# A change to a kernel

A Trainium2 kernel in raw Bass. Each change is traced through the code before it is run; then its result is given, and at the end why.

## The inputs

From the reference program:

~~~python
D_MODEL = 1024
BATCH = 1
SEQ = 256
DEPTH = 2
N_MIXERS = 3
N_ATTN_LAYERS = len(range(0, DEPTH, N_MIXERS))
N_CONV_LAYERS = len(range(1, DEPTH, N_MIXERS))
N_SGU_LAYERS = len(range(2, DEPTH, N_MIXERS))
ATTN_HEADS = 8
ATTN_HEAD_DIM = D_MODEL // (2 * ATTN_HEADS)
Q_BLOCK = 128
REL_BUCKETS = 32
REL_MAX_DIST = 128
CONV_WIDTH = 3
SGU_CHUNK = 128
SGU_GROUPS = 8
SGU_GROUP_DIM = D_MODEL // SGU_GROUPS
PEER_HEADS = 8
PEER_NKEYS = 128
PEER_EXPERTS = PEER_NKEYS * PEER_NKEYS
PEER_KEY_DIM = 256
PEER_HALF = PEER_KEY_DIM // 2
PEER_TOPK = 16
PEER_TOKEN_BLOCK = 128
EPS = 1e-6
kernel_name = "hybrid_diffattn_shortconv_gmlp_peer"
F32 = jnp.float32
_drawn_inputs = setup_inputs
def setup_inputs(seed: int = 0) -> dict:
    key = jax.random.key(seed)
    ks = iter(jax.random.split(key, 32))
    D = D_MODEL
    NA, NC, NS = N_ATTN_LAYERS, N_CONV_LAYERS, N_SGU_LAYERS
    DH = ATTN_HEAD_DIM
    def nrm(shape, scale):
        return jax.random.normal(next(ks), shape, F32) * scale
    return {
        "x": nrm((BATCH, SEQ, D), 1.0),
        "rel_bias": nrm((REL_BUCKETS, ATTN_HEADS), 0.5),
        "norm_mix": 1.0 + nrm((DEPTH, D), 0.02),
        "norm_ffn": 1.0 + nrm((DEPTH, D), 0.02),
        "attn_w_qkv": nrm((NA, D, 3 * D), D ** -0.5),
        "attn_q_gain": 1.0 + nrm((NA, DH), 0.02),
        "attn_k_gain": 1.0 + nrm((NA, DH), 0.02),
        "attn_lam_q1": nrm((NA, DH), 0.1),
        "attn_lam_k1": nrm((NA, DH), 0.1),
        "attn_lam_q2": nrm((NA, DH), 0.1),
        "attn_lam_k2": nrm((NA, DH), 0.1),
        "attn_sub_gain": 1.0 + nrm((NA, 2 * DH), 0.02),
        "attn_w_o": nrm((NA, D, D), D ** -0.5),
        "conv_w_in": nrm((NC, D, 3 * D), D ** -0.5),
        "conv_w": nrm((NC, CONV_WIDTH, D), CONV_WIDTH ** -0.5),
        "conv_w_out": nrm((NC, D, D), D ** -0.5),
        "sgu_w_in": nrm((NS, D, 2 * D), D ** -0.5),
        "sgu_v_gain": 1.0 + nrm((NS, D), 0.02),
        "sgu_w_s": nrm((NS, SGU_GROUPS, SGU_CHUNK, SGU_CHUNK), SGU_CHUNK ** -0.5),
        "sgu_b_s": 1.0 + nrm((NS, SGU_GROUPS, SGU_CHUNK), 0.02),
        "sgu_w_out": nrm((NS, D, D), D ** -0.5),
        "peer_w_q": nrm((DEPTH, D, PEER_HEADS * PEER_KEY_DIM), D ** -0.5),
        "peer_keys": nrm((DEPTH, PEER_HEADS, 2, PEER_NKEYS, PEER_HALF), PEER_HALF ** -0.5),
        "peer_u": nrm((DEPTH, PEER_EXPERTS, D), D ** -0.5),
        "peer_v": nrm((DEPTH, PEER_EXPERTS, D), 0.25),
    }
def setup_inputs(seed=0):
    import zlib
    import numpy as np
    out = dict(_drawn_inputs(seed))
    spreads = {}
    factors = {'attn_lam_q2': 2.799, 'attn_lam_k2': 5.201, 'attn_lam_k1': 2.87}
    for name, (base, spread) in spreads.items():
        noise = np.random.default_rng([zlib.crc32(name.encode()), seed]).standard_normal(out[name].shape)
        drawn = base * np.exp(spread * noise) if base else spread * noise
        out[name] = __import__('jax').numpy.asarray(drawn.astype(out[name].dtype))
    for name, factor in factors.items():
        out[name] = (out[name] * factor).astype(out[name].dtype)
    return out
~~~

## The kernel

This version passes the check below. Parts that the changes do not touch are left out, as marked.

~~~python
import math
from contextlib import ExitStack
import numpy as np
import concourse.bass as bass
from concourse import mybir
F32 = mybir.dt.float32
U32 = mybir.dt.uint32
ALU = mybir.AluOpType
ACT = mybir.ActivationFunctionType
AX = mybir.AxisListType
P = 128
D = 1024
SEQ = 256
DEPTH = 2
# ... lines 15 to 19 left out
PH = 8
TOPK = 16
NKEYS = 128
EXPERTS = NKEYS * NKEYS
SLOTS = PH * TOPK
RING = 8
SPLIT = 2
WINDOWS = DEPTH * (SEQ // P)
ALL = WINDOWS * SLOTS
CHUNK = 512
EPS = 1e-6
LAM_INIT = 0.8 - 0.6 * math.exp(-0.3 * 0)
LOW = -3.0e38
MASKED = -1.0e30
def bucket_of_distance():
    dist = P + np.arange(P)[:, None] - np.arange(SEQ)[None, :]
    n = np.maximum(dist, 0)
    exact = BUCKETS // 2
    nf = np.maximum(n, 1).astype(np.float32)
    large = exact + (np.log(nf / exact) / math.log(MAX_DIST / exact) * (BUCKETS - exact)).astype(np.int32)
    row = np.where(n < exact, n, np.minimum(large, BUCKETS - 1))
    return np.where(dist < 0, BUCKETS, row)
CONSTS = {}
for _name, _size in (("ident", P), ("iota", TOPK), ("gain_mix", DEPTH * KT), ("gain_ffn", DEPTH * KT), ("qk_gain", 2),
                     ("sub_gain", 1), ("taps", 3 * KT), ("lam", 4 * DH)):
    CONSTS[_name] = (sum(size for _, size in CONSTS.values()), _size)
CONST_COLUMNS = sum(size for _, size in CONSTS.values())
def steady_of(n):
    start = (n - 1) * SLOTS
    return {name: start + at for name, at in AT[n].items()}
AT = (
    {},
    dict(q0=12, k0=28, q1=31, k1=58,
         logits0=30, bias0=31, max0=35, exp0=36, diff0=40, turn0=43, values0=47,
         logits1=60, bias1=61, max1=65, exp1=66, diff1=71, turn1=74, values1=78,
         norm0=58, norm1=80, gain=54, y0=62, y1=86, out00=72, out10=83, out01=88, out11=92, h0=92, f0=94, h1=96, f1=98, scale=97,
# ... lines 56 to 62 stand in the diff
)
SECOND_HEAD = 0
FIRST_NORM = 8
LATE_RANK_PROJECT = {1: 0, 2: 34, 3: 59}
# ... lines 67 to 73 stand in the diff
          (3, "in", 1), (3, "in", 2), (3, "in", 3), (3, "in", 5), (3, "out", 0), (3, "out", 1), (3, "wq", 1), (3, "wq", 2), (3, "wq", 3)}
PARTS = 2
DEEP = KT // PARTS
WARM = 3
def chunk_of(n, what, c):
    return QUERY_ORDER[n][c] if what == "wq" and n in QUERY_ORDER else c
def pieces(n, c):
    return RANK_PIECES.get((n, c), 1)
def ranked_at(n, c):
    if (n, c) in RANK_AT:
        return RANK_AT[n, c]
# ... lines 85 to 90 stand in the diff
        self.number = {}
    def begin(self, key):
        self.number[key] = len(self.number)
    def bank(self, key):
        return self.banks[self.number[key] % 2]
    def read_sem(self, key):
        return self.read[self.number[key] % 2]
    def written_sem(self, key):
        return self.written[self.number[key] % 2]
    def times(self, key):
        return self.number[key] // 2
def along(sides, slot):
    for side in sides:
        while side["due"] is not None and side["due"] <= slot:
            side["due"] = next(side["steps"], None)
def begun(*steps):
    return [{"steps": s, "due": 0} for s in steps]
def build(nc, consts, x_rows, x_cols, bias_rows, ffn_rows, w_qkv, w_o, conv_w_in, conv_w_out, peer_w_q, peer_keys, peer_uv, out):
    with ExitStack() as ctx:
        def sb(name, shape, dt=F32):
            return ctx.enter_context(nc.sbuf_tensor(name, shape, dt))
        def psum(name):
            return ctx.enter_context(nc.psum_tensor(name, [P, 512], F32))
        def sem(name):
            return ctx.enter_context(nc.semaphore(name))
        h = sb("h", [P, 2, D])
# ... lines 117 to 127 left out
        ring = sb("ring", [P, RING, 2 * D])
        stream = sb("stream", [P, KT * CHUNK])
        kept = sb("kept", [P, 2, KT * CHUNK])
        work = sb("work", [P, 5 * D])
        rows, scratch, kept_work = work[:, 0:3 * D], work[:, 3 * D:], work[:, D:]
        rows1 = sb("rows1", [P, 2 * D])
        spare = sb("spare", [P, KT * CHUNK])
        vrows = spare[:, 0:2 * D].rearrange("p (b d) -> p b d", b=2)
        bias = spare[:, 2 * D:].rearrange("p (h k) -> p h k", h=HEADS)
        kT = sb("kT", [P, HEADS * SEQ + 16])
        qTa = sb("qTa", [P, HEADS, P])
        yT = qTa
        xTm = [xf[:, b, :].rearrange("p (k t) -> p k t", k=KT) for b in range(2)]
        ex = rows[:, D:3 * D].rearrange("p (i k) -> p i k", i=8)
        attn = scratch[:, 0:D].rearrange("p (i k) -> p i k", i=4)
        aT = scratch[:, D:2 * D].rearrange("p (b i q) -> p b i q", b=2, i=4)
        zT = kT[:, 0:KT * (P + 2)].rearrange("p (c t) -> p c t", c=KT)
        kTh = kT[:, 0:HEADS * SEQ].rearrange("p (b h t) -> p b h t", b=2, h=HEADS)
        qT = sb("qT", [P, 4, P])
        keysT = sb("keysT", [P, 2 * PH, NKEYS])
        score = sb("score", [P, 2, 4, NKEYS])
        pick = sb("pick", [P, 4 * TOPK, TOPK])
        cand = pick[:, 0:2 * TOPK, :].rearrange("p (j a) c -> p j a c", j=2)
        top = sb("top", [P, PH, TOPK])
        top_i = sb("top_i", [P, PH, TOPK], U32)
        top_f = sb("top_f", [P, PH, TOPK])
# ... lines 154 to 159 stand in the diff
        pos_f = sb("pos_f", [P, 2, 2, TOPK])
        row_f = sb("row_f", [P, 2, 2, TOPK])
        idx_f = sb("idx_f", [P, 2, TOPK])
        idx = sb("idx", [P, 2 * SLOTS], U32)
        gates = sb("gates", [P, 2 * SLOTS])
        idx_last = sb("idx_last", [P, 2, SPLIT], U32)
        stat = sb("stat", [P, 8])
        total = sb("total", [P, 1])
        root = sb("root", [P, 8])
        root_t = sb("root_t", [P, 8])
        scale_mix = sb("scale_mix", [P, WINDOWS])
        scale_ffn = sb("scale_ffn", [P, WINDOWS])
        mx = sb("mx", [P, 2, 8])
        sums = sb("sums", [P, 2, 8])
        lam_s = sb("lam_s", [P, 2])
        neg_lam = sb("neg_lam", [P, 1])
        gains = sb("gains", [P, 2])
        dots = sb("dots", [P, RING])
        gelu = sb("gelu", [P, RING])
        weight = sb("weight", [P, RING])
        diag = sb("diag", [P, RING, P])
        acc = [psum("acc0"), psum("acc1")]
        def pool_of(name, banks=None):
            return Pool(banks or [psum(f"{name}0"), psum(f"{name}1")], [sem(f"{name}_written{i}") for i in range(2)],
                        [sem(f"{name}_read{i}") for i in range(2)])
        pp, tt, ss, ff = pool_of("pp"), pool_of("tt"), pool_of("ss"), pool_of("ff", acc)
# ... lines 186 to 194 left out
        slices_in = sem("slices_in")
        w_first_in = [sem(f"w_first_in{i}") for i in range(4)]
        w_second_in = sem("w_second_in")
        warm_ready = sem("warm_ready")
        part_in = [sem(f"part_in{i}") for i in range(PARTS)]
        part_used = sem("part_used")
        v_first_used = sem("v_first_used")
        x_scaled = sem("x_scaled")
        x1_scaled = sem("x1_scaled")
        f_column_copied = sem("f_column_copied")
        mix_scaled = sem("mix_scaled")
        ffn_scaled = sem("ffn_scaled")
        h_ready = sem("h_ready")
        h_finished = sem("h_finished")
        gains_made = sem("gains_made")
        lam_sum = sem("lam_sum")
        lam_exp = sem("lam_exp")
        q_normed = sem("q_normed")
        k_normed = sem("k_normed")
        logit_max = sem("logit_max")
        exps = sem("exps")
        attn_ready = sem("attn_ready")
        y_ready = sem("y_ready")
        yT_ready = sem("yT_ready")
        z_ready = sem("z_ready")
        score_used = sem("score_used")
# ... lines 221 to 226 stand in the diff
        gelu_done = sem("gelu_done")
        weight_ready = sem("weight_ready")
        diag_ready = sem("diag_ready")
        v_used = sem("v_used")
        acc_read = sem("acc_read")
        out_done = sem("out_done")
        dve_step = sem("dve_step")
        out_dram = out.rearrange("a (b p) d -> (a b) p d", p=P)
        uv_dram = peer_uv.rearrange("l e d -> (l e) d")
        half_dram = peer_uv.rearrange("l e (s d) -> (l e s) d", s=2)
        in_dram = [w_qkv[0], conv_w_in[0]]
        out_w_dram = [w_o[0], conv_w_out[0]]
        STREAM = 0
        places = {STREAM: stream[:, :], 6: spare[:, :], 7: kept[:, 0, :], 8: kept[:, 1, :], 9: kept_work, 10: ring[:, 6:8, :].rearrange("p r d -> p (r d)")}
        HOLES, SLICES = 11, 12
        later_keys = kT[:, HEADS * P:HEADS * SEQ]
        holes = [(yT[:, 0:4, :].rearrange("p k t -> p (k t)"), 0, 1), (yT[:, 4:KT, :].rearrange("p k t -> p (k t)"), 1, 1),
                 (later_keys, 2, 2), (rows1[:, CHUNK:4 * CHUNK], 4, 3), (vrows[:, 1, CHUNK:2 * CHUNK], 7, 1)]
        slices = [(rows1[:, CHUNK:4 * CHUNK], 0, 3), (kT[:, KT * (P + 2):KT * (P + 2) + 2 * CHUNK], 3, 2), (rows[:, CHUNK:2 * CHUNK], 5, 1),
                  (kept_slice[:, :], 6, 1), (score[:, 1, :, :].rearrange("p j k -> p (j k)"), 7, 1)]
        scattered = {place: [part[:, i * CHUNK:(i + 1) * CHUNK] for part, _, count in parts for i in range(count)]
                     for place, parts in ((HOLES, holes), (SLICES, slices))}
        for i in range(4):
            places[2 + i] = ring[:, 2 * i:2 * i + 2, :].rearrange("p r d -> p (r d)")
        loads = [(0, "in", 0, 4), (0, "in", 2, 5), (0, "in", 1, STREAM), (0, "in", 3, 3), (0, "in", 4, 2), (0, "in", 5, 7),
                 (0, "out", 0, 8), (0, "out", 1, STREAM), (0, "wq", 0, 5), (1, "in", 2, HOLES), (1, "in", 1, 9), (0, "wq", 1, STREAM)]
# ... lines 253 to 261 left out
        row_of = [FIRST_ROWS[s % RING] if s < SLOTS else LATER_ROWS[(s - SLOTS) % len(LATER_ROWS)] for s in range(ALL)]
# ... lines 263 to 306 left out
        def _(pe):
# ... lines 308 to 330 left out
            def project_part(pool, n, what, c, src, ks, columns=slice(0, CHUNK), part=""):
                width = columns.stop - columns.start
                key = (n, what + part, c)
# ... lines 334 to 390 left out
            def turn_queries(n, c, part="", js=range(2)):
                copied(pe, pp, (n, "wq" + part, c))
                transpose4((n, "qt" + part, c), tiles(query_rows(n, c), 2 * js[0], 2 * len(js)))
            def score_keys(n, c, part="", js=range(2)):
                pe.wait_ge(keys_in, 16 * (n // 2 + 1))
                copied(pe, tt, (n, "qt" + part, c))
                key = (n, "score" + part, c)
# ... lines 398 to 477 left out
            def rank(n, c, at):
                if n and c == 0:
                    for half in range(2):
                        yield at + HALF * half
                        copied(pe, tt, (n, "f", half))
                        yield from project(pp, n, "wq", c, xT, at + HALF * half, range(HALF * half, HALF * (half + 1)))
# ... lines 484 to 511 left out
            def output(n):
                at = steady_of(n)
                for half in range(2):
                    for c in range(2):
                        yield at[f"out{c}{half}"]
                        if c == 0 and n == 1:
                            copied(pe, tt, (1, "y", half))
                        elif c == 0:
                            pe.wait_ge(yT_ready, 2 * (n - 2) + half + 1)
                        yield from project(pp, n, "out", c, yT, at[f"out{c}{half}"], range(HALF * half, HALF * (half + 1)))
# ... lines 522 to 528 left out
            def gated_input(n):
# ... lines 530 to 533 left out
                for i, c in enumerate(in_order(n)):
                    for half in range(2):
                        yield at[f"in{c}"] + HALF * half
                        if i == 0:
                            copied(pe, tt, (n, "x", half))
                        yield from project(pp, n, "in", c, xTm[n % 2], at[f"in{c}"] + HALF * half, range(HALF * half, HALF * (half + 1)))
# ... lines 540 to 549 left out
            def add_expert(s):
                n, k = divmod(s, SLOTS)
# ... lines 552 to 557 left out
                for half in range(2):
                    if n and k == 0:
                        pe.wait_ge(acc_read, 2 * (n - 1) + half + 1)
                    mm = nc.tensor.matmul(acc[half][:, :], diag[:, s % RING, :], row[:, D + half * 512:D + (half + 1) * 512],
                                          start=(k == 0), stop=(k == SLOTS - 1))
                    if s == ALL - 1 and half == 0:
# ... lines 564 to 566 left out
            sides = begun(late(1), late_input(2), turn_late("q", 0), late_input(1), turn_late("k", 0), attention(0), late_input(5),
                          turn_late("q", 1), late(2), late_input(3), turn_late("k", 1), late(3), turn_mixed(0), attention(1), turn_mixed(1),
                          output(1), turn_output(1), *(experts(1, c) for c in range(4)))
            for n in (2, 3):
                sides += begun(gated_input(n), turn_gated(n), output(n), turn_output(n), *(experts(n, c) for c in range(4)))
            for s in range(ALL):
                if s > 1:
                    add_expert(s - 2)
                along(sides, s)
# ... lines 576 to 578 left out
        def _(sp):
# ... lines 580 to 597 left out
            def load_stream(n, what, c, before, previous):
                size = DEEP * CHUNK
                for part in range(PARTS):
                    if previous is not None and part < PARTS - 1:
                        sp.wait_ge(part_used, (PARTS - 1) * (before - 1) + part + 1)
                    elif previous is not None:
                        written(sp, pp, last_reader(*previous))
                    sp.dma_start(stream[:, part * size:(part + 1) * size],
                                 matrix_of(n, what, c)[:, part * size:(part + 1) * size]).then_inc(part_in[part], 16)
            def load_holes(parts, columns):
                for part, k, count in parts:
                    sp.dma_start(part, columns[:, k * CHUNK:(k + count) * CHUNK]).then_inc(holes_in, 16)
            def load_slices(columns):
                sp.wait_ge(score_used, 8)
                written(sp, tt, (1, "qt", 3))
                for part, k, count in slices:
                    sp.dma_start(part, columns[:, k * CHUNK:(k + count) * CHUNK]).then_inc(slices_in, 16)
# ... lines 615 to 619 left out
                elif place == HOLES:
                    load_holes(holes[2:], matrix_of(n, what, c))
                elif place == SLICES:
                    load_slices(matrix_of(n, what, c))
                elif (n, what, c) not in ((0, "in", 0), (0, "in", 2)):
                    if place == 9:
                        sp.wait_ge(y_ready, 2 if n == 1 else 4)
                    elif place in previous:
                        written(sp, pp, last_reader(*previous[place]))
                    elif place == 6:
                        sp.wait_ge(logit_max, 4)
                        written(sp, values_pool(1), (1, "values", 1))
                    elif place == 10:
                        sp.wait_ge(v_used, max(s for s in range(ALL) if row_of[s] in (6, 7)) + 1)
                    sp.dma_start(places[place], matrix_of(n, what, c)).then_inc(w_in[place], 16)
                if (n, what, c) == (0, "wq", 1):
                    written(sp, pp, (0, "out", 1))
                    load_holes(holes[0:2], matrix_of(1, "in", 2))
                previous[place] = n, what, c
            for b in range(2):
                for c in range(2 - b):
                    sp.wait_ge(h_finished, 2 * (2 + b) + c + 1)
                    sp.dma_start(out_dram[b][:, c * CHUNK:(c + 1) * CHUNK], h[:, b, c * CHUNK:(c + 1) * CHUNK]).then_inc(out_done, 16)
            sp.wait_ge(out_done, 64)
        @block.gpsimd
        def _(pool):
# ... lines 646 to 651 stand in the diff
                    if s < 2:
                        pool.wait_ge(idx_ready, s + 1)
                    elif s == TOPK // 2:
                        pool.wait_ge(idx_ready, 3)
                    elif k % TOPK == 0:
                        pool.wait_ge(idx_ready, s // TOPK + 3)
                    if s < RING:
                        if ring_at(s) < 2:
                            written(pool, ff, (1, "in", 4))
                        elif ring_at(s) < 4:
                            written(pool, pp, (0, "in", 3))
                        elif ring_at(s) < 6:
                            written(pool, ff, (1, "in", 0))
                        else:
                            written(pool, pp, (0, "wqb", 0))
                    else:
                        pool.wait_ge(v_used, row_before[s] + 1)
                    dst, landed, _ = slot(s)
                    at = s % (2 * SLOTS)
                    if s < ALL - SPLIT:
                        nc.gpsimd.indirect_dma_start(dst, None, uv_dram, bass.IndirectOffsetOnAxis(idx[:, at:at + 1], 0)).then_inc(landed, 16)
# ... lines 673 to 678 stand in the diff
                nc.gpsimd.indirect_dma_start(dst[:, D:], None, half_dram, bass.IndirectOffsetOnAxis(idx_last[:, 1, last:last + 1], 0)).then_inc(v_last_in[s - ALL], 16)
        @block.scalar
        def _(act):
            def copy(pool, key, dst, scale=1.0):
                written(act, pool, key)
                width = 1
                for size in dst.shape[1:]:
                    width *= size
                src = pool.bank(key)[:, 0:width]
                if len(dst.shape) == 3:
                    src = src.rearrange("p (a c) -> p a c", a=dst.shape[1])
                nc.scalar.activation(dst, src, ACT.Copy, scale=scale).then_inc(pool.read_sem(key), 1)
            def copy_scaled(key, dst, columns):
                written(act, tt, key)
                for j in range(4):
                    ins = nc.scalar.activation(dst[:, j, :], tt.bank(key)[:, j * P:(j + 1) * P], ACT.Copy, scale=columns[:, j:j + 1])
                    if j < 3 and key[0:2] == (0, "f"):
                        ins.then_inc(f_column_copied, 1)
                ins.then_inc(tt.read_sem(key), 1)
            def copy_in(pool, n, c):
                if n < 2:
                    dst = mixed_rows(n, c) if c < 4 else vrows[:, n, (c - 4) * CHUNK:(c - 3) * CHUNK]
                else:
                    dst = rows[:, 0:CHUNK]
                act.wait_ge(mix_scaled, n + 1)
                copy(pool, (n, "in", c), dst, scale_mix[:, n:n + 1])
# ... lines 705 to 727 left out
            def copy_queries(n, c, part="", js=range(2)):
                act.wait_ge(ffn_scaled, n + 1)
                dst = query_rows(n, c)[:, 256 * js[0]:256 * js[0] + 256 * len(js)]
                copy(pp, (n, "wq" + part, c), dst, scale_ffn[:, n:n + 1])
            def copy_turned(n, c, part="", js=range(2)):
                copy(tt, (n, "qt" + part, c), qT[:, 2 * js[0]:2 * js[0] + 2 * len(js), :])
            def copy_scores(n, c, part="", js=range(2)):
# ... lines 735 to 738 left out
                key = (n, "score" + part, c)
# ... lines 740 to 743 left out
            def exponential_gates(n, c, js=range(2)):
                act.wait_ge(best_ready, PH * n + 2 * c + js[-1] + 1)
                nc.scalar.activation(best_e[:, js[0]:js[-1] + 1, :], best_e[:, js[0]:js[-1] + 1, :], ACT.Exp).then_inc(best_exp, len(js))
            def front():
# ... lines 748 to 766 left out
                exponentials(0, 0, 0, 8)
                copy_qk(0, "k", 1)
                copy_in(pp, 0, 4)
                copy_attention(0, 0, 0)
                copy_values(0, 0)
                exponentials(0, 1, 0, 8)
                copy_y(0, 0)
                copy_in(pp, 0, 5)
                copy_attention(0, 1, 0)
                copy_values(0, 1)
                copy_y(0, 1)
                written(act, pp, (0, "in", 5))
                copy_f(0, 0)
                copy_f(0, 1)
                copy_queries(0, 0, "a", range(0, 1))
                copy_turned(0, 0, "a", range(0, 1))
                copy_scores(0, 0, "a", range(0, 1))
                copy_queries(0, 0, "b", range(1, 2))
                copy_turned(0, 0, "b", range(1, 2))
                copy_in(ff, 1, 0)
                copy_scores(0, 0, "b", range(1, 2))
                exponential_gates(0, 0, range(0, 1))
                copy_in(ff, 1, 4)
            def rank(n, c, at):
                yield at + 8
                copy_queries(n, c)
                yield at + 10
# ... lines 794 to 801 stand in the diff
            def late(c):
                yield from rank(0, c, LATE_RANK_PROJECT[c])
            def late_input(c):
                yield LATE_IN_PROJECT[c] + 8
                copy_in(pp, 1, c)
            def turn_late(what, c):
                yield steady_of(1)[f"{what}{c}"] + 1
                copy_qk(1, what, c)
            def attention(c):
                at = steady_of(1)
                for half in range(2):
                    yield at[f"exp{c}"] + 2 * half
                    exponentials(1, c, 4 * half, 4)
                for kb in range(2):
                    yield at[f"turn{c}"] + kb + 1
                    copy_attention(1, c, kb)
                yield at[f"values{c}"] + 1
                copy_values(1, c)
            def turn_mixed(c):
                yield steady_of(1)[f"y{c}"] + 1
                copy_y(1, c)
            def output(n):
                at = steady_of(n)
                for c in range(2):
                    yield at[f"f{c}"] + 1
                    copy_f(n, c)
# ... lines 828 to 835 left out
            def new_keys():
                yield steady_of(1)["wq3"] + 14
# ... lines 838 to 841 left out
            def gated_input(n):
                at = steady_of(n)
                for c in range(2):
                    yield at["x"] + c + 1
                    if c == 0:
                        act.wait_ge(dot_done, SLOTS * (n - 1))
# ... lines 848 to 863 left out
            def weigh(s):
                r = s % RING
                at = s % (2 * SLOTS)
# ... lines 867 to 869 left out
                nc.scalar.activation(weight[:, r:r + 1], gelu[:, r:r + 1], ACT.Copy, scale=gates[:, at:at + 1]).then_inc(weight_ready, 1)
                act.wait_ge(weight_ready, s + 1)
                if s >= RING:
                    act.wait_ge(v_used, s - RING + 1)
                nc.scalar.activation(diag[:, r, :], ident, ACT.Copy, scale=weight[:, r:r + 1]).then_inc(diag_ready, 1)
            front()
            sides = begun(second_head(), late(1), late_input(2), turn_late("q", 0), late_input(1), turn_late("k", 0), attention(0),
                          late_input(5), turn_late("q", 1), late(2), late_input(3), turn_late("k", 1), new_gain(1), late(3), turn_mixed(0),
                          attention(1), turn_mixed(1), output(1), *(experts(1, c) for c in range(4)), new_keys())
            for n in (2, 3):
                sides += begun(gated_input(n), turn_gated(n), new_gain(n), output(n), *(experts(n, c) for c in range(4)))
            for s in range(ALL):
                weigh(s)
                along(sides, s)
# ... lines 884 to 886 left out
        def _(dve):
# ... lines 888 to 1041 left out
            def ranked(n, c, part="", js=range(2)):
                copied(dve, ss, (n, "score" + part, c))
                j0, j1 = js[0], js[-1] + 1
                first, last = 4 * (c % 2) + 2 * j0, 4 * (c % 2) + 2 * j1
                yield from top16([score_of(n, c)[:, j, :] for j in range(2 * j0, 2 * j1)], [top[:, k, :] for k in range(first, last)],
                                 [top_i[:, k, :] for k in range(first, last)])
                if j1 == 2:
# ... lines 1049 to 1052 left out
                shape = [P, j1 - j0, TOPK, TOPK]
                link(nc.vector.tensor_tensor(cand[:, j0:j1, :, :], halves[:, :, 0, :].unsqueeze(3).to_broadcast(shape),
# ... lines 1055 to 1059 left out
                link(nc.vector.tensor_scalar(pos2[:, j0:j1, 0, :], pos[:, j0:j1, :], 4, None, ALU.logical_shift_right))
                link(nc.vector.tensor_scalar(pos2[:, j0:j1, 1, :], pos[:, j0:j1, :], TOPK - 1, None, ALU.bitwise_and))
                link(nc.vector.tensor_copy(pos_f[:, j0:j1, :, :], pos2[:, j0:j1, :, :]))
                yield
                picked = pos_f[:, j0:j1, :, :].rearrange("p j s k -> p (j s k)")
                hot = pick[:, 2 * TOPK * j0:2 * TOPK * j1, :]
                shape = [P, 2 * TOPK * (j1 - j0), TOPK]
                link(nc.vector.tensor_tensor(hot, picked.unsqueeze(2).to_broadcast(shape), iota.unsqueeze(1).to_broadcast(shape), ALU.is_equal))
                yield
                by_half = hot.rearrange("p (h k) a -> p h k a", k=TOPK)
                link(nc.vector.tensor_tensor(by_half, by_half, top_f[:, first:last, :].unsqueeze(2).to_broadcast([P, 2 * (j1 - j0), TOPK, TOPK]),
                                             ALU.mult))
                yield
                link(nc.vector.tensor_reduce(row_f[:, j0:j1, :, :].rearrange("p j s k -> p (j s k)"), hot, AX.X, ALU.add))
                yield
                link(nc.vector.scalar_tensor_tensor(out=idx_f[:, j0:j1, :], in0=row_f[:, j0:j1, 0, :], scalar=float(NKEYS), in1=row_f[:, j0:j1, 1, :],
                                                    op0=ALU.mult, op1=ALU.add))
                at = n % 2 * SLOTS + (2 * c + j0) * TOPK
                size = (j1 - j0) * TOPK
                link(nc.vector.tensor_scalar(idx[:, at:at + size], idx_f[:, j0:j1, :].rearrange("p j k -> p (j k)"),
                                             float(n // 2 * EXPERTS), None, ALU.add))
                if (n, c) == (WINDOWS - 1, 3):
                    for half in range(2):
                        link(nc.vector.tensor_scalar(idx_last[:, half, :], idx_f[:, 1, TOPK - SPLIT:TOPK], 2.0, float(2 * (n // 2) * EXPERTS + half),
                                                     ALU.mult, ALU.add))
                dve.sem_inc(idx_ready, j1 - j0)
                pair = best[:, 2 * c + j0:2 * c + j1, :]
                link(nc.vector.tensor_tensor(best_e[:, j0:j1, :], pair, pair[:, :, 0:1].to_broadcast([P, j1 - j0, TOPK]), ALU.subtract))
                dve.sem_inc(best_ready, j1 - j0)
            def first_head():
                half = TOPK // 2
                copied(dve, ss, (0, "scorea", 0))
                rows2 = [score[:, 0, j, :] for j in range(2)]
                whole(top8(rows2, [top[:, k, 0:half] for k in range(2)], [top_i[:, k, 0:half] for k in range(2)]))
                link(nc.vector.tensor_copy(top_f[:, 0:2, 0:half], top_i[:, 0:2, 0:half]))
# ... lines 1095 to 1099 left out
                shape = [P, half, half]
                link(nc.vector.tensor_tensor(few.rearrange("p (a c) -> p a c", c=half), top[:, 0, 0:half].unsqueeze(2).to_broadcast(shape),
                                             top[:, 1, 0:half].unsqueeze(1).to_broadcast(shape), ALU.add))
                whole(top8([few], [best[:, 0, 0:half]], [pos[:, 0, 0:half]]))
                first_indices(0, half, 3)
                for j in range(2):
                    ins = nc.vector.match_replace(rows2[j], top[:, j, 0:half], rows2[j], LOW)
                link(ins)
                whole(top8(rows2, [top[:, k, half:TOPK] for k in range(2)], [top_i[:, k, half:TOPK] for k in range(2)]))
                link(nc.vector.tensor_copy(top_f[:, 0:2, half:TOPK], top_i[:, 0:2, half:TOPK]))
                shape = [P, TOPK, TOPK]
                link(nc.vector.tensor_tensor(cand[:, 0, :, :], top[:, 0, :].unsqueeze(2).to_broadcast(shape),
                                             top[:, 1, :].unsqueeze(1).to_broadcast(shape), ALU.add))
                flat = cand[:, 0, :, :].rearrange("p a c -> p (a c)")
                link(nc.vector.match_replace(flat, best[:, 0, 0:half], flat, LOW))
                whole(top8([flat], [best[:, 0, half:TOPK]], [pos[:, 0, half:TOPK]]))
                first_indices(half, TOPK, 4)
                link(nc.vector.tensor_tensor(best_e[:, 0, :], best[:, 0, :], best[:, 0, 0:1].to_broadcast([P, TOPK]), ALU.subtract))
                dve.sem_inc(best_ready, 1)
            def first_indices(first, last, bits):
                span = 1 << bits
                count = last - first
                where = pos[:, 0, first:last]
                link(nc.vector.tensor_scalar(pos2[:, 0, 0, 0:count], where, bits, None, ALU.logical_shift_right))
                link(nc.vector.tensor_scalar(pos2[:, 0, 1, 0:count], where, span - 1, None, ALU.bitwise_and))
                link(nc.vector.tensor_copy(pos_f[:, 0, :, 0:count], pos2[:, 0, :, 0:count]))
                shape = [P, 2, count, span]
                hot = pick[:, 32:48, 0:span].rearrange("p (h k) a -> p h k a", h=2)
                link(nc.vector.tensor_tensor(hot, pos_f[:, 0, :, 0:count].unsqueeze(3).to_broadcast(shape),
                                             iota[:, 0:span].unsqueeze(1).unsqueeze(1).to_broadcast(shape), ALU.is_equal))
                link(nc.vector.tensor_tensor(hot, hot, top_f[:, 0:2, 0:span].unsqueeze(2).to_broadcast(shape), ALU.mult))
                link(nc.vector.tensor_reduce(row_f[:, 0, :, 0:count], hot, AX.X, ALU.add))
                link(nc.vector.scalar_tensor_tensor(out=idx_f[:, 0, 0:count], in0=row_f[:, 0, 0, 0:count], scalar=float(NKEYS),
                                                    in1=row_f[:, 0, 1, 0:count], op0=ALU.mult, op1=ALU.add))
                later = max(first, 1)
                link(nc.vector.tensor_copy(idx[:, later:last], idx_f[:, 0, later - first:count]))
                dve.sem_inc(idx_ready, 1)
            def gate_values(n, c, js=range(2)):
                j0, j1 = js[0], js[-1] + 1
# ... lines 1139 to 1144 stand in the diff
                link(nc.vector.tensor_tensor(g3, best_e[:, j0:j1, :], best_s[:, j0:j1].unsqueeze(2).to_broadcast([P, j1 - j0, TOPK]), ALU.mult))
            def paced(steps, at, per_slot):
                for i, _ in enumerate(steps):
                    if int((i + 1) / per_slot) > int(i / per_slot):
                        yield at + int((i + 1) / per_slot)
            def front():
                link(nc.vector.memset(diag[:, 0:4, :], 0.0))
                dve.sem_inc(warm_ready, 1)
                dve.wait_ge(const_in, 16)
                dve.wait_ge(x_first_in, 16)
                scale_columns(xT, 0, 4)
                dve.wait_ge(x_cols_in[0], 16)
                scale_columns(xT, 4, KT)
                prepare_gains()
                dve.wait_ge(x_in[0], 16)
                whole(scale_for_mixer(0))
                whole(norm_qk(pp, 0, 0))
                prepare_lambda()
                whole(norm_qk(pp, 0, 2))
                whole(norm_qk(pp, 0, 1))
                dve.wait_ge(bias_in, 16)
                for bank_no in range(4):
                    add_bias(0, bank_no)
                negative_max(0, 0)
                whole(norm_qk(pp, 0, 3))
                whole(difference(0, 0))
                for bank_no in range(4, 8):
                    add_bias(0, bank_no)
                negative_max(0, 1)
                whole(norm_values(0, 0))
                whole(difference(0, 1))
                whole(norm_values(0, 1))
                dve.wait_ge(x_in[1], 16)
                whole(scale_for_mixer(1))
                add_output(0, 0)
                add_output(0, 1)
                whole(scale_for_experts(0))
                expert_rows(0)
                first_head()
                gate_values(0, 0, range(0, 1))
            def first_norm():
                yield FIRST_NORM
                yield from paced(norm_qk(ff, 1, 0), FIRST_NORM, 1)
            def second_head():
                yield SECOND_HEAD
                yield from paced(ranked(0, 0, "b", range(1, 2)), SECOND_HEAD, 3)
                yield SECOND_HEAD + 7
                gate_values(0, 0, range(1, 2))
            def late(c):
# ... lines 1194 to 1200 stand in the diff
                yield at
                yield from paced(norm_qk(pp, 1, c), at, 1)
            def attention(c):
                at = steady_of(1)
                for i in range(4):
                    yield at[f"bias{c}"] + i
                    add_bias(1, 4 * c + i)
                yield at[f"max{c}"]
                negative_max(1, c)
                yield at[f"diff{c}"]
                yield from paced(difference(1, c), at[f"diff{c}"], 1)
                yield at[f"norm{c}"]
                yield from paced(norm_values(1, c), at[f"norm{c}"], 1)
            def output(n):
                at = steady_of(n)
                for c in range(2):
                    yield at[f"h{c}"]
                    add_output(n, c)
                yield at["scale"]
                yield from paced(scale_for_experts(n), at["scale"], 1)
                yield at["scale"] + 3
                expert_rows(n)
            def experts(n, c):
# ... lines 1224 to 1230 stand in the diff
                yield at["x"] + 4
                yield from paced(scale_for_mixer(n), at["x"] + 4, 1)
                yield at["x"] + 7
                if n == 2:
                    link(nc.vector.memset(zT[:, :, 0:2], 0.0))
                else:
                    link(nc.vector.tensor_copy(zT[:, :, 0:2], zT[:, :, P:P + 2]))
                for c in gated_order(n):
                    yield at[f"z{c}"]
                    copied(dve, pp, (n, "in", 2 + c))
                    key = (n, "in", 4 + c)
                    written(dve, pp, key)
                    part = rows[:, 0:CHUNK]
                    link(nc.vector.scalar_tensor_tensor(out=part, in0=pp.bank(key)[:, :], scalar=scale_mix[:, n:n + 1], in1=part,
                                                        op0=ALU.mult, op1=ALU.mult))
                    dve.sem_inc(pp.read_sem(key), 1)
                    dve.sem_inc(z_ready, 1)
            def convolve(n):
                at = steady_of(n)
                for c in gated_order(n):
                    for w in range(3):
                        yield at[f"conv{c}"] + w
                        if w == 0:
                            copied(dve, tt, (n, "z", c))
                        for k in range(4 * c, 4 * c + 4):
                            z = zT[:, k, w:w + P]
# ... lines 1257 to 1262 left out
                for c in range(2):
# ... lines 1264 to 1266 left out
                    part = yT[:, 4 * c:4 * c + 4, :]
                    link(nc.vector.tensor_tensor(part, part, tt.bank(key)[:, :].rearrange("p (k t) -> p k t", t=P), ALU.mult))
                    dve.sem_inc(tt.read_sem(key), 1)
                    dve.sem_inc(yT_ready, 1)
            def finish(n):
                b = n % 2
                yield SLOTS * (n + 1)
                if n == WINDOWS - 1:
                    dve.wait_ge(v_first_used, 1)
                else:
                    dve.wait_ge(v_used, SLOTS * (n + 1))
                for c in range(2):
                    if n == WINDOWS - 1 and c == 1:
# ... lines 1280 to 1284 left out
            def dot(s):
                row, landed, count = slot(s)
                dve.wait_ge(landed, count)
                nc.vector.tensor_tensor_reduce(row[:, 0:D], row[:, 0:D], xf[:, s // SLOTS % 2, :], 1.0, 0.0, ALU.mult, ALU.add,
                                               dots[:, s % RING:s % RING + 1]).then_inc(dot_done, 1)
            front()
            sides = begun(*(finish(n) for n in range(WINDOWS - 1)))
            sides += begun(second_head(), first_norm(), late_input(2), late(1), late_input(1), attention(0), late(2), late_input(3), late(3), attention(1),
                           output(1), *(experts(1, c) for c in range(4)))
            for n in (2, 3):
                sides += begun(gated_input(n), convolve(n), output(n), *(experts(n, c) for c in range(4)))
            for s in range(ALL):
                dot(s)
                along(sides, s)
# ... lines 1299 to 1305 left out
def laid_out(inputs):
# ... lines 1307 to 1309 left out
    parts = dict(ident=np.eye(P, dtype=np.float32), iota=np.tile(np.arange(TOPK, dtype=np.float32), (P, 1)),
# ... lines 1311 to 1314 left out
    return dict(
# ... lines 1316 to 1320 left out
        peer_keys=inputs["peer_keys"].reshape(DEPTH, 2 * PH, NKEYS, P).transpose(0, 3, 1, 2).reshape(DEPTH, P, 2 * PH * NKEYS),
# ... lines 1322 to 1335 left out
~~~

## The check

Each version is built for the chip and then run in the instruction-level simulator with its race detector on. The run must end, and the outputs must be finite and agree with the reference within bounds. A version can fail by a data race, a semaphore race, a deadlock, NaN or inf, wrong values, a read of memory that it has not written, or a refusal by the build. The simulator fills memory that was never written with NaN and refuses most reads of bytes that still belong to an earlier tile. The race detector takes semaphore waits and drains, with what follows from them, as order. Queue order serves between TensorE's matmuls and transposes, except in the row-tile case below; on another engine it does not order a compute instruction's write after an earlier compute instruction's read, whatever the distance. It also counts as data races, when nothing orders them, two engines on one PSUM bank and 32-partition quadrant, reads included; two matmuls from different row tiles of one tiling mode into one bank and quadrant; and two Pool instructions in which different Q7 cores both read or both write the same 16 partitions, the cores being counted from each operand's start partition. A wait on an engine's compute instruction covers its earlier compute instructions. Most reads of SBUF or PSUM bytes last written under another tensor's name are refused, padding included.

## Change 1, to the kernel above

~~~diff
--- before.py
+++ after.py
@@ -56,7 +56,7 @@
          wq0=98, wq1=106, wq2=114, wq3=122),
     dict(x=2, in2=6, in4=16, in3=26, in5=36, in0=46, in1=56, z0=25, z1=45, turn_z0=27, turn_z1=47, turn_g0=57, turn_g1=67,
          conv0=38, conv1=50, gain=67, times0=60, times1=69, out00=70, out10=75, out01=79, out11=83, h0=83, f0=85, h1=87, f1=89,
-         scale=88, wq0=92, wq1=106, wq2=161, wq3=188),
+         scale=88, wq0=92, wq1=106, wq2=160, wq3=188),
     dict(x=2, in3=6, in5=15, in2=24, in4=42, in0=51, in1=69, z0=51, z1=25, turn_z0=53, turn_z1=27, turn_g0=62, turn_g1=80,
          conv0=61, conv1=31, gain=80, times0=68, times1=82, out00=77, out10=82, out01=87, out11=91, h0=91, f0=93, h1=95, f1=97,
          scale=96, wq0=98, wq1=108, wq2=132, wq3=156),
@@ -67,7 +67,7 @@
 QUERY_ORDER = {1: (2, 3, 1, 0)}
 RANK_AT = {(0, 3): 75, (1, 2): 133, (1, 3): 149}
 HALF = KT // 2
-RANK_PIECES = {(0, 1): 1.5, (0, 2): 1.5, (0, 3): 1.25, (1, 0): 2, (2, 0): 1.25, (2, 2): 1.15, (2, 3): 1.15, (3, 0): 1.5}
+RANK_PIECES = {(0, 1): 1.5, (0, 2): 1.5, (0, 3): 1.25, (1, 0): 2, (2, 0): 1.25, (2, 2): 1.25, (2, 3): 1.15, (3, 0): 1.5}
 LATE_IN_PROJECT = {2: 9, 1: 17, 5: 26, 3: 43}
 LATE_NORM = {2: 24, 1: 27, 3: 54}
 SHARED = {(1, "in", 0), (1, "in", 4), (1, "in", 5), (1, "out", 0), (1, "wq", 0), (1, "wq", 1),
@@ -85,6 +85,11 @@
     return 13 + (steady_of(n)[f"wq{c}"] if n else LATE_RANK_PROJECT[c])
 def gates_from(n, c):
     return int(15 / pieces(n, c)) + 1
+def powers_at(n, c):
+    at = ranked_at(n, c) + gates_from(n, c)
+    return at + (RING - 1 if at < SLOTS else 5)
+def gates_at(n, c):
+    return ranked_at(n, c) + gates_from(n, c) + 5
 class Pool:
     def __init__(self, banks, written, read):
         self.banks, self.written, self.read = banks, written, read
@@ -154,6 +159,7 @@
         kept_slice = sb("kept_slice", [P, CHUNK])
         best = sb("best", [P, PH, TOPK])
         best_e = sb("best_e", [P, 2, TOPK])
+        euler = sb("euler", [P, TOPK // 2])
         best_s = sb("best_s", [P, 2])
         pos = sb("pos", [P, 2, TOPK], U32)
         pos2 = sb("pos2", [P, 2, 2, TOPK], U32)
@@ -221,6 +227,7 @@
         idx_ready = sem("idx_ready")
         best_ready = sem("best_ready")
         best_exp = sem("best_exp")
+        euler_set = sem("euler_set")
         uv_in = [sem(f"uv_in{i}") for i in range(RING)]
         v_last_in = [sem(f"v_last_in{i}") for i in range(SPLIT)]
         dot_done = sem("dot_done")
@@ -646,6 +653,18 @@
             pool.wait_ge(const_in, 16)
             pool.wait_ge(x_cols_in[1], 16)
             nc.gpsimd.tensor_tensor(xT1, xT1, gain_mix[:, 0:KT].unsqueeze(2).to_broadcast([P, KT, P]), ALU.mult).then_inc(x1_scaled, 1)
+            nc.gpsimd.memset(euler[:, :], math.e).then_inc(euler_set, 1)
+            pool.wait_ge(euler_set, 1)
+            def powers(n, c):
+                half = TOPK // 2
+                for i in range(4):
+                    yield powers_at(n, c) + i
+                    pool.wait_ge(best_ready, PH * n + 2 * c + 2)
+                    part = best_e[:, i // 2, i % 2 * half:(i % 2 + 1) * half]
+                    raised = nc.gpsimd.tensor_tensor(part, euler[:, :], part, ALU.pow)
+                    if i % 2:
+                        raised.then_inc(best_exp, 1)
+            sides = begun(*(powers(n, c) for n in range(WINDOWS) for c in range(4) if n or c))
             for n in range(WINDOWS):
                 for k in range(SLOTS):
                     s = n * SLOTS + k
@@ -673,6 +692,7 @@
                     else:
                         last = s - ALL + SPLIT
                         nc.gpsimd.indirect_dma_start(dst[:, 0:D], None, half_dram, bass.IndirectOffsetOnAxis(idx_last[:, 0, last:last + 1], 0)).then_inc(landed, 16)
+                    along(sides, s)
             for s in range(ALL - SPLIT, ALL):
                 dst, _, _ = slot(s)
                 last = s - ALL + SPLIT
@@ -794,8 +814,6 @@
                 copy_turned(n, c)
                 yield at + 12
                 copy_scores(n, c)
-                yield ranked_at(n, c) + gates_from(n, c)
-                exponential_gates(n, c)
             def second_head():
                 yield SECOND_HEAD + 6
                 exponential_gates(0, 0, range(1, 2))
@@ -1139,6 +1157,8 @@
                 at = n % 2 * SLOTS + (2 * c + j0) * TOPK
                 size = (j1 - j0) * TOPK
                 dve.wait_ge(best_exp, PH * n + 2 * c + j1)
+                if n >= 2:
+                    dve.wait_ge(weight_ready, (n - 2) * SLOTS + (2 * c + j1) * TOPK)
                 link(nc.vector.tensor_reduce(best_s[:, j0:j1], best_e[:, j0:j1, :], AX.X, ALU.add))
                 link(nc.vector.reciprocal(best_s[:, j0:j1], best_s[:, j0:j1]))
                 g3 = gates[:, at:at + size].rearrange("p (h k) -> p h k", k=TOPK)
@@ -1194,7 +1214,7 @@
                 at = ranked_at(0, c)
                 yield at
                 yield from paced(ranked(0, c), at, pieces(0, c))
-                yield at + gates_from(0, c) + 1
+                yield gates_at(0, c)
                 gate_values(0, c)
             def late_input(c):
                 at = LATE_NORM[c]
@@ -1224,7 +1244,7 @@
                 at = ranked_at(n, c)
                 yield at
                 yield from paced(ranked(n, c), at, pieces(n, c))
-                yield at + gates_from(n, c) + 1
+                yield gates_at(n, c)
                 gate_values(n, c)
             def gated_input(n):
                 at = steady_of(n)
~~~

### Trace

1. The hunks in order.
   - `AT[2]`: wq2 moves 161 to 160.
   - `RANK_PIECES[(2, 2)]`: 1.15 becomes 1.25.
   - New `powers_at` and `gates_at`.
   - New tensor `euler` [P, 8] F32.
   - New semaphore `euler_set`.
   - Pool: memset of `euler`, then generators `powers` raise `best_e` and increment `best_exp`, driven by `along(sides, s)`.
   - ScalarE `rank` loses its `exponential_gates`.
   - VectorE `gate_values` gains a `weight_ready` wait for n >= 2.
   - VectorE `late` and `experts` run the gates at `gates_at`.

2. Shapes and legality. `part = best_e[:, i // 2, i % 2 * half:(i % 2 + 1) * half]` with half = 8 is [P, 8]: i=0 gives head 0 columns 0..7, i=1 columns 8..15, i=2 and 3 the same for head 1. `euler[:, :]` is also [P, 8], SBUF, F32. No operand is in PSUM, which the Trainium skill's GPSIMD page forbids for this engine. Whether Pool accepts `ALU.pow` in `tensor_tensor` the Trainium skill does not say, so some doubt remains. The value is e^x with x = score minus the largest, so x <= 0 and the result lies in (0, 1]. The rounding of e in fp32 costs about |x| times 3e-8. Operand order is base `euler`, exponent `part`.

3. First writer of `euler`: the Pool memset, followed by `pool.wait_ge(euler_set, 1)` before any power. All Pool operands start at partition 0, so each Q7 core keeps its own 16 partitions. The four powers touch disjoint columns, each in place over an identical pattern.

4. Can Pool read `best_e` before VectorE writes it? Pool waits `best_ready >= 8n + 2c + 2`. Increments: first head 1, second head 1, then 2 per chunk. For (0,1) the wait is 4, for (3,3) it is 32. Each equals the total after that chunk's subtraction, so the write is covered.

5. Does VectorE read before Pool finishes? `raised.then_inc(best_exp, 1)` fires at i=1 and i=3. For (0,1) VectorE waits for 4: 2 from ScalarE, 2 from Pool. The increment at i=3 covers the earlier powers. For (1,0) the target is 10, for (3,3) 32, and both totals match.

6. Two engines now increment `best_exp`. Could a Pool increment meet the wait for 2? Pool's first power waits `best_ready >= 4`, published by `ranked(0, 1)`, which starts at slot 13. VectorE passes the wait for `best_exp >= 2` at slot 7. The chain ScalarE, `best_exp` 2, VectorE, `best_ready` 4, Pool orders the increments, so every wait has a single set that can meet it.

7. `best_e` holds only one chunk, and the gates moved 4 slots later. Does the next chunk's subtraction overtake them?

   | chunk | ranked | at | gates | next chunk at |
   |---|---|---|---|---|
   | 0,1 | 13 | 24 | 29 | 58 |
   | 0,2 | 47 | 58 | 63 | 88 |
   | 0,3 | 75 | 88 | 93 | 119 |
   | 1,0 | 111 | 119 | 124 | 135 |
   | 1,1 | 119 | 135 | 140 | 149 |
   | 1,2 | 133 | 149 | 154 | 165 |
   | 1,3 | 149 | 165 | 170 | 246 |
   | 2,0 | 233 | 246 | 251 | 263 |
   | 2,1 | 247 | 263 | 268 | 314 |
   | 2,2 | 301 | 314 | 319 | 343 |
   | 2,3 | 329 | 343 | 348 | 378 |
   | 3,0 | 367 | 378 | 383 | 393 |
   | 3,1 | 377 | 393 | 398 | 417 |
   | 3,2 | 401 | 417 | 422 | 441 |
   | 3,3 | 425 | 441 | 446 | none |

   The subtraction falls at about slot `at` - 1. The narrowest case is (1,1), with gates at 140 and the next subtraction near 148. The gates always come first.

8. Are gates ready for `weigh`? First uses: (0,1) 32, (0,2) 64, (0,3) 96, (1,0) 128, (2,0) 256, (2,2) 320, (2,3) 352, (3,0) 384. The gates run at 29, 63, 93, 124, 251, 319, 348, 383, all ahead. At 319 the code runs `dot(319)`, then the gates, then `dot(320)`, so a wait on `dot_done` 321 would cover them. The wait inside `weigh` is in left-out lines. Without the two constants, (2,2) would land later than 319; both edits serve this edge.

9. Deadlock between VectorE at the gates and Pool? For (0,1), Pool issues gathers 31..34 around its powers. Gather 34 needs the former row's expert, 26 under an eight-row ring. VectorE stands at slot 29 with dots 0..29 done. ScalarE `weigh(26)` has its dot and gate, and PE adds expert 26 in its loop 28, behind side work up to slot 27. Gather 32 needs `idx_ready` 5, published before slot 24.

10. Later windows: powers at at+5..at+8. (2,2): gathers 320..322 need `idx_ready` 23, published before 314. With six later rows gather 322 needs expert 316, and VectorE waits at 319, beyond it. (3,0): gather 386 needs expert 380 against VectorE at 383. Boundary (1,0): powers 126..129, gates 124; the row of 129 would have been last used near 121 if the row order is natural. `LATER_ROWS` is left out; its length and order are not settled by the printed lines. The RING - 1 versus 5 split in `powers_at` fits eight and six rows.

11. `gates` reuse. Region n % 2 still holds window n-2, read by ScalarE. The removed exponential used to order those reads. The new wait for (2,0) is `weight_ready >= 32`, for (3,3) `128 + 128 = 256`: exactly the `weigh` instructions that read the region. Windows 0 and 1 write fresh columns. That write after read closes.

12. Other coverage lost with the block. ScalarE lost a wait on `best_ready`; a `dot_done` wait per slot would cover earlier VectorE work, but that line and the waits in `copy_scores` are left out. `dots` reuse goes through landing, `v_used` and `diag_ready`, independent of the removed block.

13. wq2 at 160: PE projects from 288. Window 3's in2 starts its halves at 280 and 284, and in4 starts at 298. The `pp` order in5, in2, wq2, in4 is unchanged, so bank numbering and weight order hold. ScalarE copies at 296, 298 and 300, before VectorE ranks at 301.

14. Forecast: no printed line gives a fault. The riskiest new access is the overwrite of `gates` in window n >= 2, closed by `dve.wait_ge(weight_ready, ...)`; the shared `best_exp` is closed by `best_ready`. Remaining doubt is `ALU.pow` on Pool and the left-out row order. The version is expected to pass.

Verdict before the run: it passes the check (chance of passing: 82 in 100).

### Result

The version passed the check.

## Why change 1 passed

A near version failed with a data race:

~~~text
RaceCondition: Single-core race (core 0)
WRITE(gates) without proper synchronization with prior op READ(gates) which is Activation instruction #1128, but this WRITE is only synchronized with Activation instructions through #1123.
Prior Instruction I-7545 : ACT Activation wait:S[gelu_done]>=321 out=[dt.float32@weight_set:[[8, 128], [1, 1]]] in=[dt.float32@gelu_set:[[8, 128], [1, 1]], 0, dt.float32@gates_set+64:[[256, 128], [1, 1]], 0] func=ActivationFunctionType.Copy  update:S[weight_ready]++1
[cut]
~~~

From that version to this one:

~~~diff
--- before.py
+++ after.py
@@ -57,5 +57,5 @@
     dict(x=2, in2=6, in4=16, in3=26, in5=36, in0=46, in1=56, z0=25, z1=45, turn_z0=27, turn_z1=47, turn_g0=57, turn_g1=67,
          conv0=38, conv1=50, gain=67, times0=60, times1=69, out00=70, out10=75, out01=79, out11=83, h0=83, f0=85, h1=87, f1=89,
-         scale=88, wq0=92, wq1=106, wq2=161, wq3=188),
+         scale=88, wq0=92, wq1=106, wq2=160, wq3=188),
     dict(x=2, in3=6, in5=15, in2=24, in4=42, in0=51, in1=69, z0=51, z1=25, turn_z0=53, turn_z1=27, turn_g0=62, turn_g1=80,
          conv0=61, conv1=31, gain=80, times0=68, times1=82, out00=77, out10=82, out01=87, out11=91, h0=91, f0=93, h1=95, f1=97,
@@ -68,5 +68,5 @@
 RANK_AT = {(0, 3): 75, (1, 2): 133, (1, 3): 149}
 HALF = KT // 2
-RANK_PIECES = {(0, 1): 1.5, (0, 2): 1.5, (0, 3): 1.25, (1, 0): 2, (2, 0): 1.25, (2, 2): 1.15, (2, 3): 1.15, (3, 0): 1.5}
+RANK_PIECES = {(0, 1): 1.5, (0, 2): 1.5, (0, 3): 1.25, (1, 0): 2, (2, 0): 1.25, (2, 2): 1.25, (2, 3): 1.15, (3, 0): 1.5}
 LATE_IN_PROJECT = {2: 9, 1: 17, 5: 26, 3: 43}
 LATE_NORM = {2: 24, 1: 27, 3: 54}
~~~

The fragile place is the lead of `gate_values(2, 2)` over its first reader. `weigh(320)` reads `gates` at 320 % 256 = 64, the first column of that chunk, and `for s in range(ALL):` runs `dot(s)` before `along(sides, s)`.

With `wq2=160` and `(2, 2): 1.25`, `ranked_at` is 13 + 128 + 160 = 301 and `gates_from` is 13. `return ranked_at(n, c) + gates_from(n, c) + 5` then gives 319. VectorE writes the gates after `dot(319)` and before `dot(320)`, whose result expert 320 needs.

The near version had 161 and 1.15: 302 + 14 + 5 = 321, so the write came after `dot(321)`. Its message shows the read with `wait:S[gelu_done]>=321` at `gates_set+64`, which is expert 320, with the write synchronized only through Activation #1123, short of #1128. The writer is likely the multiply in `gate_values(2, 2)`.

`dve.wait_ge(weight_ready, ...)` asks only for 96 there. It protects window 0's reads, not this one. Either constant alone gives 320, still after `dot(320)` (not run). The rule comes from the code's schedule; the message shows the missing order.

On a chip. No chip run of this version is shown, and a pass in the simulator leaves that open.

The trace in hindsight. Step 8 decided it: gates at 319 against first use at 320, with both constants named as needed. Its table in step 7 recounts correctly. Step 14 ranked the `weight_ready` overwrite as the riskiest access; that line closes the reads of window n - 2, while the near failure was the current window's own read, closed in step 8. The pass settles for the simulator that `ALU.pow` on Pool builds and gives acceptable values, and that gathers, rows and powers do not deadlock. Steps 8, 10 and 12 rested partly on left-out lines: the waits in `weigh`, `LATER_ROWS`, and the waits in `copy_scores`.

To carry over. When a step that fills a shared buffer is moved later in a slot-driven schedule, compute its slot for every chunk and compare it with the chunk's first consumer, counting whether side work runs before or after the main instruction of the slot. A wait that protects the old contents does not make the new contents arrive in time.
